# A change to a kernel

A Trainium2 kernel in Tile. Each change is traced through the code before it is run; then its result is given, and at the end why.

## The inputs

From the reference program:

~~~python
D_MODEL = 2048
BATCH = 1
SEQ = 256
DEPTH = 1
MOBA_HEADS = 8
MOBA_HEAD_DIM = 128
MOBA_WIDTH = MOBA_HEADS * MOBA_HEAD_DIM
MOBA_BLOCK = 256
MOBA_TOPK = 3
MOBA_Q_CHUNK = 64
PARTIAL_ROPE_DIM = MOBA_HEAD_DIM // 4
MLA_HEADS = 8
MLA_NOPE_DIM = 128
MLA_ROPE_DIM = 64
MLA_V_DIM = 128
MLA_Q_RANK = 512
MLA_KV_RANK = 256
MLA_WIDTH = MLA_HEADS * MLA_V_DIM
MLA_Q_BLOCK = 128
ROPE_THETA = 500000.0
D_FF = -(-8 * D_MODEL // (3 * 256)) * 256
EPS = 1e-6
N_BRANCHES = 2
IN_SIZES = (MOBA_WIDTH, MOBA_WIDTH, MOBA_WIDTH, MLA_Q_RANK, MLA_KV_RANK, MLA_ROPE_DIM, N_BRANCHES * D_MODEL)
IN_COLS = sum(IN_SIZES)
kernel_name = "hybrid_moba_mla_gated_block"
_drawn_inputs = setup_inputs
def setup_inputs(seed: int = 0) -> dict:
    key = jax.random.key(seed)
    ks = jax.random.split(key, 17)
    def dense(k, shape, fan_in):
        return jax.random.normal(k, shape, jnp.float32) * (fan_in ** -0.5)
    def gain(k, shape):
        return 1.0 + 0.02 * jax.random.normal(k, shape, jnp.float32)
    L = DEPTH
    return {
        "x": jax.random.normal(ks[0], (BATCH, SEQ, D_MODEL), jnp.float32),
        "positions": jnp.broadcast_to(jnp.arange(SEQ, dtype=jnp.int32), (BATCH, SEQ)),
        "attn_norm": gain(ks[1], (L, D_MODEL)),
        "w_in": dense(ks[2], (L, D_MODEL, IN_COLS), D_MODEL),
        "q_norm": gain(ks[3], (L, MLA_Q_RANK)),
        "w_uq": dense(ks[4], (L, MLA_Q_RANK, MLA_HEADS * (MLA_NOPE_DIM + MLA_ROPE_DIM)), MLA_Q_RANK),
        "kv_norm": gain(ks[5], (L, MLA_KV_RANK)),
        "w_ukv": dense(ks[6], (L, MLA_KV_RANK, MLA_HEADS * (MLA_NOPE_DIM + MLA_V_DIM)), MLA_KV_RANK),
        "w_branch_a": dense(ks[7], (L, MOBA_WIDTH, D_MODEL), MOBA_WIDTH),
        "w_branch_b": dense(ks[8], (L, MLA_WIDTH, D_MODEL), MLA_WIDTH),
        "w_out": dense(ks[9], (L, D_MODEL, D_MODEL), D_MODEL),
        "ffn_norm": gain(ks[10], (L, D_MODEL)),
        "w_gate": dense(ks[11], (L, D_MODEL, D_FF), D_MODEL),
        "w_up": dense(ks[12], (L, D_MODEL, D_FF), D_MODEL),
        "w_down": dense(ks[13], (L, D_FF, D_MODEL), D_FF),
        "final_norm": gain(ks[14], (D_MODEL,)),
    }
def setup_inputs(seed=0):
    import zlib
    import numpy as np
    out = dict(_drawn_inputs(seed))
    spreads = {}
    factors = {'attn_norm': 8.0, 'q_norm': 8.0, 'kv_norm': 8.0, 'ffn_norm': 3.927, 'final_norm': 2.786}
    for name, (base, spread) in spreads.items():
        noise = np.random.default_rng([zlib.crc32(name.encode()), seed]).standard_normal(out[name].shape)
        drawn = base * np.exp(spread * noise) if base else spread * noise
        out[name] = __import__('jax').numpy.asarray(drawn.astype(out[name].dtype))
    for name, factor in factors.items():
        out[name] = (out[name] * factor).astype(out[name].dtype)
    return out
~~~

## The kernel

This version passes the check below. Parts that the changes do not touch are left out, as marked.

~~~python
import math
from contextlib import ExitStack
import numpy as np
import concourse.bass as bass
import concourse.tile as tile
from concourse import mybir
from concourse._compat import with_exitstack
from concourse.masks import make_identity
F32 = mybir.dt.float32
F32R = mybir.dt.float32r
I32 = mybir.dt.int32
AF = mybir.ActivationFunctionType
OP = mybir.AluOpType
P = 128
NT = 2
S = NT * P
D = 2048
DFF = 5632
HEADS = 8
QR, KVR, ROPE = 512, 256, 64
THETA = 500000.0
EPS = 1e-6
BIG = -3.0e38
SC_A = 128 ** -0.5
SC_B = 192 ** -0.5
CQ0 = 3 * 1024
CKV0 = CQ0 + QR
GA0 = CKV0 + KVR + ROPE
GB0 = GA0 + D
RAWS = 4
AHEAD = 3
START = 8
TAIL = 4
TSLOTS = 33
RAWS2 = 2
SEVEN_FIRST = "1 5 2 3 6 4 7 a20 a22 a30 a32 b20 b22 b30 b32"
BETWEEN = "1 a20 5 2 a22 3 6 a30 4 7 a32 b20 b22 b30 b32"
DOWN = "a20 a22 a30 a32 1 5 a40 2 3 a42 6 4 7 b20 b22 b30 b32 b40 b42"
def _inv2pi_parts():
    from fractions import Fraction
    digits = "0.15915494309189533576888376337251436203445964574045644874766734405889679763422653509"
    r = Fraction(digits)
    parts = []
    for _ in range(5):
        e = math.floor(math.log2(float(abs(r))))
        q = Fraction(2) ** (e - 10)
        c = q * (r // q)
        parts.append(float(c))
        r -= c
    return parts
@with_exitstack
def block_kernel(ctx: ExitStack, tc, x, positions, attn_norm, w_in, q_norm, w_uq, kv_norm, w_ukv,
                 w_branch_a, w_branch_b, w_out, ffn_norm, w_gate, w_up, w_down, final_norm,
                 inv_freq, out):
    nc = tc.nc
    ctx.enter_context(tc.manual_schedule())
    consts = ctx.enter_context(tc.tile_pool(name="consts", bufs=1))
    rawp = ctx.enter_context(tc.tile_pool(name="raw", bufs=RAWS))
    splitp = ctx.enter_context(tc.tile_pool(name="split", bufs=AHEAD + 1))
    tpool = ctx.enter_context(tc.tile_pool(name="big", bufs=TSLOTS))
    attn_ctx = ctx.enter_context(ExitStack())
    work = attn_ctx.enter_context(tc.tile_pool(name="work", bufs=2))
    psum = ctx.enter_context(tc.tile_pool(name="psum", bufs=4, space=bass.MemoryType.PSUM))
    def const(shape, name, dt=F32):
        return consts.tile(shape, dt, name=name)
    def acon(shape, name, dt=F32):
        return work.tile(shape, dt, name=name, tag=name, bufs=1)
    def big(shape, name, dt=F32):
        assert int(np.prod(shape[1:])) == 1024
        return tpool.tile(shape, dt, name=name, tag="T")
    def tps(shape, name, tag="tp"):
        return psum.tile(shape, F32, name=name, tag=tag)
# ... lines 73 to 77 left out
    def load_x(c0, n, eng):
        eng.dma_start(xt[c0 // 512][:, :, c0 % 512:c0 % 512 + n],
                      x[:, c0:c0 + n].rearrange("(t p) n -> p t n", p=P))
# ... lines 81 to 87 left out
    invf = const([P, 32], "invf")
    gcol = {"attn": 0, "q": 0, "kv": 4, "ffn": 6}
    def load_gain(key, g):
        n = g.shape[0] // P
        nc.sync.dma_start(grow[key != "attn"][gcol[key]:gcol[key] + n, :], g.rearrange("(k p) -> k p", p=P))
# ... lines 93 to 100 left out
    def gains(i):
        g = gT[i] = const([P, P], f"gT{i}")
        gps = tps([P, P], f"gps{i}")
        nc.tensor.transpose(gps, grow[i], ident)
        nc.vector.tensor_copy(g, gps)
    def gain(key, k):
        return gT[key != "attn"][:, gcol[key] + k: gcol[key] + k + 1]
    L = {}
    def rstd(ss, n, name, apart=False):
        v, r, t = [const([P, NT], name + x) for x in ("_v", "", "_t")]
        def root():
            nc.vector.tensor_reduce(out=v, in_=ss, axis=mybir.AxisListType.X, op=OP.add)
            nc.vector.tensor_scalar(v, v, 1.0 / n, EPS, op0=OP.mult, op1=OP.add)
            if apart:
                later(1, lambda: nc.scalar.activation(t, v, AF.Sqrt))
            else:
                nc.scalar.activation(t, v, AF.Sqrt)
        def invert():
            nc.vector.reciprocal(r, t)
            nc.vector.tensor_mul(t, r, r)
            nc.vector.tensor_mul(t, t, v)
            nc.vector.tensor_scalar(t, t, -0.5, 1.5, op0=OP.mult, op1=OP.add)
            nc.vector.tensor_mul(r, r, t)
        L[name[5:] + "_v"] = v
        return r, root, invert
    junk = const([P, 512], "junk", mybir.dt.bfloat16)
    def sumsq(src, acc):
        nc.scalar.activation(junk[:, :src.shape[-1]], src, AF.Square, accum_out=acc)
    def split_out(src, hi, lo, scale=None):
        if scale is None:
            nc.scalar.copy(hi, src)
            nc.vector.tensor_sub(lo, src, f32(hi))
        else:
            nc.scalar.mul(hi, src, scale)
            nc.vector.scalar_tensor_tensor(lo, src, scale, f32(hi), op0=OP.mult, op1=OP.subtract)
    def transpose4(nat, hi, lo, name, key=None, k0=0, nk=4, j0=0, first=False):
        for j in range(j0, nk, 2):
            tp = tps([P, 2, S], f"{name}_tp{j}")
            for k in range(2):
                for t in range(NT):
                    nc.tensor.transpose(tp[:, k, t * P:(t + 1) * P],
                                        nat[:, t, (j + k) * P:(j + k + 1) * P], ident)
            if key is None:
                split_out(tp, hi[:, j:j + 2, :], lo[:, j:j + 2, :])
            else:
                gk = [gain(key, k0 + j + k) for k in range(2)]
                for k in range(2):
                    if first:
                        nc.vector.tensor_scalar(hi[:, j + k, :], tp[:, k, :], gk[k], None, op0=OP.mult)
                    else:
                        nc.scalar.mul(hi[:, j + k, :], tp[:, k, :], gk[k])
                for k in range(2):
                    nc.vector.scalar_tensor_tensor(lo[:, j + k, :], tp[:, k, :], gk[k], f32(hi[:, j + k, :]),
                                                   op0=OP.mult, op1=OP.subtract)
    def spread(d, nat, hi, lo, name, key=None, k0=0):
        for i in range(2):
            later(d + i, lambda i=i: transpose4(nat, hi, lo, name, key, k0, 2 * i + 2, 2 * i))
    def turned(nat, F, name, j, key=None, k0=0, tag="tp"):
        tp = tps([P, 2, S], f"{name}_tp{j}", tag)
        for k in range(2):
            for t in range(NT):
                nc.tensor.transpose(tp[:, k, t * P:(t + 1) * P], nat[:, t, (j + k) * P:(j + k + 1) * P], ident)
        if key is None:
            nc.scalar.copy(F[:, j:j + 2, :], tp)
        else:
            for k in range(2):
                nc.scalar.mul(F[:, j + k, :], tp[:, k, :], gain(key, k0 + j + k))
    def cut(F, name):
        hi, lo = [big([P, 4, S], name + x, F32R) for x in "hl"]
        nc.scalar.copy(hi, F)
        nc.vector.tensor_sub(lo, F, f32(hi))
        return hi, lo
    def row_sums(F0, F1, name):
        q = [big([P, 2, 4, P], f"{name}q{i}") for i in range(2)]
        o = [[big([P, 2, 4, P], f"{name}q{i}{x}", F32R) for x in "hl"] for i in range(2)]
        a11, a12, a21, a22 = F0[:, :, 0:P], F1[:, :, 0:P], F0[:, :, P:S], F1[:, :, P:S]
        v = nc.vector
        def add():
            v.tensor_add(q[0][:, 0], a21, a22)
            v.tensor_sub(q[0][:, 1], q[0][:, 0], a11)
            v.tensor_sub(q[1][:, 0], a11, a21)
            v.tensor_sub(q[1][:, 1], a12, q[0][:, 1])
        def finish():
            for i in range(2):
                nc.scalar.copy(o[i][0], q[i])
                v.tensor_sub(o[i][1], q[i], f32(o[i][0]))
        return o, add, finish
    def rope(o1, o2, x1, x2, c, s, shape, name):
        ts = [work.tile(shape, F32, name=f"{name}_{i}", tag=f"rope{i}", bufs=1) for i in range(4)]
        nc.vector.tensor_mul(ts[0], x1, c)
        nc.vector.tensor_mul(ts[1], x2, s)
        nc.vector.tensor_mul(ts[2], x2, c)
        nc.vector.tensor_mul(ts[3], x1, s)
        nc.vector.tensor_sub(o1, ts[0], ts[1])
        nc.vector.tensor_add(o2, ts[2], ts[3])
    rt = {}
    def rope_tables():
# ... lines 198 to 214 left out
        def angles():
            v.tensor_copy(posf, posi)
            for t in range(NT):
                v.tensor_scalar(a[:, t, :], invf, posf[:, t:t + 1], None, op0=OP.mult)
            v.tensor_copy(ah, a)
            v.tensor_sub(al, a, ahf)
        def products():
            for i, (src, j) in enumerate([(ahf, 0), (ahf, 1), (ahf, 2), (al, 0), (al, 1)]):
                v.tensor_scalar(f[:, i], src, c[j], None, op0=OP.mult)
            v.tensor_copy(n_i, scr[:, 0:320])
            v.tensor_copy(n_f, n_i)
            v.tensor_sub(scr[:, 0:320], scr[:, 0:320], n_f)
        def sums():
            v.tensor_add(acc, fl[:, 2], fl[:, 4])
            for src, j in ((ahf, 3), (ahf, 4), (al, 2), (al, 3)):
                v.scalar_tensor_tensor(acc, src.rearrange("p t f -> p (t f)"), c[j], acc, op0=OP.mult, op1=OP.add)
            for i in (1, 3, 0):
                v.tensor_add(acc, acc, fl[:, i])
        def wrap():
            v.tensor_scalar(scr[:, 704:768], acc, 0.25, None, op0=OP.add)
            v.tensor_copy(ti, tf)
            v.tensor_copy(tn, ti)
            v.tensor_sub(tf, tf, tn)
        def fold():
            for op, back in ((OP.is_gt, OP.subtract), (OP.is_lt, OP.add)):
                v.tensor_scalar(tn, tf, 0.5 if op == OP.is_gt else -0.5, None, op0=op)
                v.tensor_tensor(tf, tf, tn, op=back)
            v.tensor_scalar(tf, tf, 0.49999997, -0.49999997, op0=OP.min, op1=OP.max)
        def sines():
            nc.scalar.activation(sc.rearrange("p a t f -> p (a t f)"), tf, AF.Sin, scale=2.0 * math.pi)
            for i in range(2):
                v.tensor_copy(sa[:, i], sc[:, i].rearrange("p t (f two) -> p t f two", two=2)[:, :, :, 0])
        return [angles, products, sums, wrap, fold, sines]
    jobs = []
    def job(w, kt, lhs, done, name):
        jobs.append(dict(w=w, kt=kt, n=w.shape[1], lhs=lhs, done=done, name=name))
    def pair(w, kt, ops, begin, name, order):
        jobs.append(dict(w=w, kt=kt, ops=ops, begin=begin, name=name, order=order))
    later_q = {}
    now = [0]
    def later(d, fn):
        later_q.setdefault(now[0] + d, []).append(fn)
    def lhs_of(tiles_hi, tiles_lo):
        return lambda kt, t: (tiles_hi[kt // 4][:, kt % 4, t * P:(t + 1) * P],
                              tiles_lo[kt // 4][:, kt % 4, t * P:(t + 1) * P])
    ssx = const([P, NT, 4], "ssx")
    xh = [big([P, 4, S], f"xh{c}", F32R) for c in range(4)]
    xl = [big([P, 4, S], f"xl{c}", F32R) for c in range(4)]
    R = {}
    def x_piece(i):
        c, j = divmod(i, 2)
        transpose4(xt[c], xh[c], xl[c], f"xT{c}", "attn", 4 * c, 2 * j + 2, 2 * j, first=i == 0)
    def x_squares(c):
        for t in range(NT):
            sumsq(xt[c][:, t, :], ssx[:, t, c:c + 1])
    xlhs = lhs_of(xh, xl)
    win = lambda c0, n: w_in[:, c0:c0 + n]
    def scaled(ps, nat, r, eng="v"):
        for t in range(NT):
            if eng == "v":
                nc.vector.tensor_scalar(nat[:, t], ps[t], r[:, t:t + 1], None, op0=OP.mult)
            else:
                nc.scalar.mul(nat[:, t], ps[t], r[:, t:t + 1])
    R["x"], x_root, x_invert = rstd(ssx, D, "rstd_x")
# ... lines 279 to 281 left out
    def cq_done(ps):
        nat = big([P, NT, 512], "cq")
        L["cqh"], L["cql"] = [big([P, 4, S], n, F32R) for n in ("cqh", "cql")]
        def leave():
            scaled(ps, nat, R["x"])
            for t in range(NT):
                sumsq(nat[:, t, :], ssq[:, t])
        later(3, leave)
        spread(6, nat, L["cqh"], L["cql"], "cqT", "q")
        later(6, q_root)
        later(8, q_invert)
# ... lines 293 to 302 left out
        def rotate():
            rope(krn[:, :, 0:32], krn[:, :, 32:64], a[:, :, 0:32], a[:, :, 32:64], rt["cos"], rt["sin"],
                 [P, NT, 32], "krope")
            for i in range(2):
                nc.scalar.copy(krs[:, :, 0, i, :], krn)
            for i in range(2):
                nc.vector.tensor_sub(krs[:, :, 1, i, :], krn, f32(krs[:, :, 0, 0, :]))
        def turn():
            tp = tps([P, 2, S], "kr_tp")
            for l in range(2):
                for t in range(NT):
                    nc.tensor.transpose(tp[:, l, t * P:(t + 1) * P],
                                        f32(krs[:, t, l]).rearrange("p i d -> p (i d)"), ident)
            nc.scalar.copy(kr, tp)
# ... lines 317 to 322 left out
    def gate_done(key, c):
        def done(ps):
            nat = gates[key, c] = big([P, NT, 512], f"g{key}{c}")
            scaled(ps, nat, R["x"])
        return done
    def sigmoid(key, c):
        g = gates[key, c]
        nc.scalar.activation(g, g, AF.Sigmoid)
    yT = {}
    PT = [acon([P, 2, 512], f"PT{i}", F32R) for i in range(2)]
    for p in PT:
        nc.gpsimd.memset(f32(p[:, :, 0:P]), 0.0)
    def attention(branch, h, passes, v_of, scale, d1=3, d2=2):
        st = {}
        def stage_s():
            ps = tps([P, NT, S], f"s{branch}{h}")
# ... lines 339 to 342 left out
            s = work.tile([P, 384], F32, name=f"sm{branch}{h}", tag="s")
            mx = work.tile([P, NT], F32, name=f"mx{branch}{h}", tag="mx")
            rs = work.tile([P, NT], F32, name=f"rs{branch}{h}", tag="rs")
            sl = (slice(0, P), slice(P, 384))
            nc.vector.tensor_add(s[:, sl[0]], ps[:, 0, :P], maskf[:, sl[0]])
            for t, src, add in ((0, ps[:, 0, P:], s[:, sl[0]]), (1, ps[:, 1, :], maskf[:, sl[1]])):
                nc.vector.tensor_tensor_reduce(out=s[:, sl[t]], in0=src, in1=add, scale=1.0,
                                               scalar=BIG, op0=OP.add, op1=OP.max, accum_out=mx[:, t:t + 1])
            nc.vector.tensor_scalar(mx, mx, -scale, None, op0=OP.mult)
            for t in range(NT):
                nc.scalar.activation(s[:, sl[t]], s[:, sl[t]], AF.Exp, bias=mx[:, t:t + 1], scale=scale,
                                     accum_out=rs[:, t:t + 1])
            nc.vector.reciprocal(rs, rs)
            for t in range(NT):
                nc.vector.tensor_scalar(s[:, sl[t]], s[:, sl[t]], rs[:, t:t + 1], None, op0=OP.mult)
            st["p"] = s
            later(d1, stage_t)
        def stage_t():
            s = st["p"]
            tp = tps([P, 384], f"pT{branch}{h}")
            for i, j in enumerate((2, 0, 1)):
                nc.tensor.transpose(tp[:, i * P:(i + 1) * P], s[:, j * P:(j + 1) * P], ident)
            pt = st["pt"] = PT[h % 2]
            split_out(tp, pt[:, 0, P:512], pt[:, 1, P:512])
            later(d2, stage_y)
        def stage_y():
            yp = tps([P, S], f"y{branch}{h}")
            pt = st["pt"]
            i = 0
            for kt in range(NT):
                vh, vl = v_of(kt)
                r = slice(256, 512) if kt == 0 else slice(0, 256)
                for l, q in ((vh, 0), (vl, 0), (vh, 1)):
                    nc.tensor.matmul(yp, lhsT=l, rhs=pt[:, q, r], start=i == 0, stop=i == 5)
                    i += 1
            yh, yl = yT[branch]
            split_out(yp, yh[h // 4][:, h % 4, :], yl[h // 4][:, h % 4, :])
        stage_s()
    def scores(t, lh, ll, k):
        if t == 0:
            return [(l, k[:, :, 0:P]) for l in (lh, ll)]
        return [(lh, k[:, 0]), (lh, k[:, 1]), (ll, k[:, 0])]
    def new_y(b):
        yT[b] = ([big([P, 4, S], f"y{b}h{i}", F32R) for i in range(2)],
                 [big([P, 4, S], f"y{b}l{i}", F32R) for i in range(2)])
    def uq_done(c):
        def done(ps):
# ... lines 390 to 393 left out
            qrn = work.tile([P, NT, 2, ROPE], F32, name=f"qrn{c}", tag="qrn", bufs=1)
            qrs = work.tile([P, NT * 2, 2, ROPE], F32R, name=f"qrs{c}", tag="qrs", bufs=1)
# ... lines 396 to 399 left out
            def rotate():
                for t in range(NT):
                    cs = rt["cos"][:, t, None, :].to_broadcast([P, 2, 32])
                    sn = rt["sin"][:, t, None, :].to_broadcast([P, 2, 32])
                    rope(qrn[:, t, :, 0:32], qrn[:, t, :, 32:64], hv[:, t, :, 128:160], hv[:, t, :, 160:192],
                         cs, sn, [P, 2, 32], f"qrope{c}{t}")
                flat = qrn.rearrange("p t h d -> p (t h) d")
                split_out(flat, qrs[:, :, 0], qrs[:, :, 1])
            def nope_T():
                tp = tps([P, 2, S], f"qn_tp{c}")
                for j in range(2):
                    for t in range(NT):
                        nc.tensor.transpose(tp[:, j, t * P:(t + 1) * P], nat[:, t, j * 192:j * 192 + P], ident)
                split_out(tp, qn[:, 0], qn[:, 1])
            def rope_T():
                tp = tps([P, 2, S], f"qr_tp{c}")
                for j in range(2):
                    for t in range(NT):
                        nc.tensor.transpose(tp[:, j, t * P:(t + 1) * P],
                                            f32(qrs[:, 2 * t + j]).rearrange("p l d -> p (l d)"), ident)
                nc.scalar.copy(qr, tp)
            later(2, nope_T)
            later(4, rotate)
            later(6, rope_T)
        return done
    def ukv_done(c):
        def done(ps):
            kn = work.tile([P, NT, 2, P], F32, name=f"kn{c}", tag="kn", bufs=1)
# ... lines 428 to 435 left out
            def go():
                tp = tps([P, 2, S], f"kn_tp{c}")
                for j in range(2):
                    for t in range(NT):
                        nc.tensor.transpose(tp[:, j, t * P:(t + 1) * P], kn[:, t, j, :], ident)
                split_out(tp, kT[:, 0], kT[:, 1])
# ... lines 442 to 444 left out
            for j in range(2):
                later(7 + 3 * j, lambda j=j: mla_head(c, j))
        return done
    def mla_head(c, j):
        qn, kn, qr, kr, v = L["qn", c], L["kn", c], L["qr", c // 2][:, c % 2], L["kr"], L["v", c]
        def passes(t):
            q = slice(t * P, (t + 1) * P)
            rope_part = [(qr[:, j, q], kr[:, :, 0:P])] if t == 0 else [(qr[:, j, q], kr[:, l]) for l in range(2)]
            return scores(t, qn[:, 0, j, q], qn[:, 1, j, q], kn[:, :, j]) + rope_part
        attention("b", 2 * c + j, passes,
                  lambda kt: (v[:, 0, kt, j * P:(j + 1) * P], v[:, 1, kt, j * P:(j + 1) * P]), SC_B)
    def qk_done(key, c):
        def done(ps):
# ... lines 458 to 460 left out
            def rotate(t):
                cs = rt["cos_a"][:, t, None, :].to_broadcast([P, 4, 16])
                sn = rt["sin_a"][:, t, None, :].to_broadcast([P, 4, 16])
                rope(hv[:, t, :, 0:16], hv[:, t, :, 16:32], hv[:, t, :, 0:16], hv[:, t, :, 16:32],
                     cs, sn, [P, 4, 16], f"{key}rope{c}{t}")
            if key == "q":
                T = L[key, c] = [big([P, 4, S], f"{key}T{l}{c}", F32R) for l in "hl"]
            else:
                T = L[key, c] = [big([P, 2, 2, S], f"{key}T{i}{c}", F32R) for i in range(2)]
            for t in range(NT):
                later(4 + t, lambda t=t: rotate(t))
            if key == "q":
                spread(7, nat, T[0], T[1], f"{key}T{c}")
            else:
                for i in range(2):
                    later(7 + i, lambda i=i: transpose4(nat[:, :, 256 * i:], T[i][:, 0], T[i][:, 1],
                                                        f"{key}T{c}{i}", nk=2))
        return done
    def v_done(c):
        def done(ps):
            hi, lo = L["va", c] = [big([P, NT, 512], f"va{l}{c}", F32R) for l in "hl"]
            for t in range(NT):
                split_out(ps[t], hi[:, t], lo[:, t], R["x"][:, t:t + 1])
            if c == 0:
                new_y("a")
            for j in range(4):
                later(2 + 4 * j, lambda j=j: moba_head(c, j))
        return done
    def moba_head(c, j):
        (qh, ql), kt, (vh, vl) = L["q", c], L["k", c], L["va", c]
        def passes(t):
            q = slice(t * P, (t + 1) * P)
            return scores(t, qh[:, j, q], ql[:, j, q], kt[j // 2][:, :, j % 2])
        attention("a", 4 * c + j, passes,
                  lambda kt: (vh[:, kt, j * P:(j + 1) * P], vl[:, kt, j * P:(j + 1) * P]), SC_A)
    def wb_done(c):
        def done(ps):
            g = gates["b", c]
            for t in range(NT):
                nc.vector.tensor_mul(g[:, t], ps[t], g[:, t])
        return done
    mF, mop = {}, {}
    hop, hF, aF, aop = {}, {}, {}, {}
    ssh = const([P, NT, 4], "ssh")
    ssf = const([P, NT, 4], "ssf")
    R["h"], h_root, h_invert = rstd(ssh, D, "rstd_h", True)
    R["h0"], h0_root, h0_invert = rstd(ssh[:, :, 0:1], 512, "rstd_h0", True)
    hs = const([P, NT], "hs")
    def wa_done(c):
        def done(ps):
            a, b = gates["a", c], gates["b", c]
            for t in range(NT):
                nc.vector.tensor_mul(a[:, t], ps[t], a[:, t])
            nc.vector.tensor_add(b, a, b)
            if c < 2:
                mF[c] = big([P, 4, S], f"mF{c}")
                for i in range(2):
                    later(2 + i, lambda i=i: turned(b, mF[c], f"mT{c}", 2 * i))
                def ready():
                    mop[c] = cut(mF[c], f"m{c}")
                    if c == 1:
                        mop["s"], add, finish = row_sums(mF[0], mF[1], "m")
                        later(1, add)
                        later(2, finish)
                later(4, ready)
            else:
                mop[c] = [big([P, 4, S], f"m{c}{x}", F32R) for x in "hl"]
                spread(2, b, *mop[c], f"mT{c}")
        return done
    def h_leaves(c, ps, keys):
        h = xt[c]
        for t in range(NT):
            nc.vector.tensor_add(h[:, t], ps[keys[t]], h[:, t])
            sumsq(h[:, t], ssh[:, t, c:c + 1])
        d = (6, 7, 1, 2)[c]
        if c == 0:
            later(2, h0_root)
            later(5, h0_invert)
        st = {}
        def rows():
            st["n"] = big([P, NT, 512], f"hr{c}")
            for t in range(NT):
                nc.scalar.mul(st["n"][:, t], h[:, t], R["h0"][:, t:t + 1])
            hF[c] = big([P, 4, S], f"hF{c}")
        def ready():
            hop[c] = cut(hF[c], f"h{c}")
            if c == 1:
                hop["s"], add, finish = row_sums(hF[0], hF[1], "h")
                later(1, add)
                later(2, finish)
        later(d, rows)
        for i in range(2):
            later(d + 2 + i, lambda i=i: turned(st["n"], hF[c], f"hT{c}", 2 * i, "ffn", 4 * c))
        later(d + 4, ready)
        if c == 3:
            later(1, h_root)
            later(4, h_invert)
            def both():
                nc.vector.tensor_mul(hs, L["h0_v"], R["h0"])
                nc.vector.tensor_mul(hs, hs, R["h"])
            later(5, both)
    def alone(jb, A, B):
        ps, pos = jb["accs"], jb["pos"]
        for u, dst, key in (("P1", A[:, 0], "22"), ("P5", B[:, 1], "12"), ("P6", B[:, 0], "22"), ("P7", A[:, 1], "22")):
            later(pos[u], lambda dst=dst, key=key: nc.scalar.copy(dst, ps[key]))
    def to_residual(jb, j, name):
        A, B = big([P, NT, 512], f"{name}A{j}"), big([P, NT, 512], f"{name}B{j}")
        alone(jb, A, B)
        for i, x in enumerate((A, B)):
            later(jb["pos"]["P7"] + 1 + i, lambda i=i, x=x: nc.vector.tensor_add(xt[2 * j + i], xt[2 * j + i], x))
    def wout_begin(j):
        def begin(jb):
            ps, pos = jb["accs"], jb["pos"]
            to_residual(jb, j, "wo")
            later(pos["a"] + 1, lambda: h_leaves(2 * j, ps, ("11", "21")))
            later(pos["b"], lambda: h_leaves(2 * j + 1, ps, ("12", "22")))
        return begin
    def gu_begin(c):
        def begin(jb):
            ps, pos = jb["accs"], jb["pos"]
            A, B = big([P, NT, 512], f"ga{c}"), big([P, NT, 512], f"up{c}")
            alone(jb, A, B)
            def gate():
                for t, k in enumerate(("11", "21")):
                    nc.vector.tensor_add(A[:, t], ps[k], A[:, t])
                    nc.scalar.activation(A[:, t], A[:, t], AF.Silu, scale=hs[:, t:t + 1])
                for t in range(NT):
                    nc.scalar.mul(A[:, t], A[:, t], hs[:, t:t + 1])
            def up():
                for t, k in enumerate(("12", "22")):
                    nc.vector.tensor_add(B[:, t], ps[k], B[:, t])
                    nc.vector.tensor_mul(A[:, t], A[:, t], B[:, t])
                aF[c] = big([P, 4, S], f"aF{c}")
            later(pos["a"] + 1, gate)
            later(pos["b"], up)
            for i in range(2):
                later(pos["b"] + 3 + i, lambda i=i: turned(A, aF[c], f"aT{c}", 2 * i))
        return begin
    def load_gfin():
        gf = L["gf"] = [big([P, 2, 512], f"gf{i}") for i in range(2)]
        for i in range(2):
            nc.sync.dma_start(gf[i].rearrange("p a b -> p (a b)"),
                              final_norm[i * 1024:(i + 1) * 1024].partition_broadcast(P))
    vf = const([P, NT], "vf")
    o_dram = out.rearrange("(t p) n -> p t n", p=P)
    def dn_begin(j):
        def begin(jb):
            ps, pos = jb["accs"], jb["pos"]
            to_residual(jb, j, "dn")
            def leave(i):
                h = xt[2 * j + i]
                for t in range(NT):
                    nc.vector.tensor_add(h[:, t], ps[("11", "21", "12", "22")[2 * i + t]], h[:, t])
                    sumsq(h[:, t], ssf[:, t, 2 * j + i:2 * j + i + 1])
                later(3, lambda: nc.vector.tensor_mul(h, h, L["gf"][j][:, i, None, :].to_broadcast([P, NT, 512])))
            if j == 0:
                later(pos["a"], lambda: leave(0))
                later(pos["b"], lambda: leave(1))
        return begin
    def begin_norm():
        nc.vector.tensor_reduce(out=vf, in_=ssf[:, :, 0:2], axis=mybir.AxisListType.X, op=OP.add)
        nc.vector.tensor_scalar(vf, vf, EPS * D, None, op0=OP.add)
        nc.scalar.activation(warm, warm, AF.Sqrt)
    def last_slab(t, ps):
        h, sq = xt[2][:, t], ssf[:, t, 2:3]
        nc.vector.tensor_add(h, ps, h)
        sumsq(h, sq)
        nc.vector.tensor_mul(h, h, L["gf"][1][:, 0])
        nc.vector.tensor_add(vf[:, t:t + 1], vf[:, t:t + 1], sq)
    def last_done(t, ps):
        h, g = xt[3], L["gf"][1][:, 1]
        v, r, u, ss = [const([P, n], f"{x}_f{t}") for x, n in (("v", 1), ("r", 1), ("u", 1), ("ss", 2))]
        for i in range(2):
            sl = slice(256 * i, 256 * i + 256)
            nc.vector.tensor_add(h[:, t, sl], ps[:, sl], h[:, t, sl])
            sumsq(h[:, t, sl], ss[:, i:i + 1])
        nc.vector.tensor_scalar(v, ss[:, 0:1], ss[:, 1:2], vf[:, t:t + 1], op0=OP.add, op1=OP.add)
        nc.scalar.activation(u, v, AF.Sqrt, scale=1.0 / D)
        nc.vector.reciprocal(r, u)
        nc.vector.scalar_tensor_tensor(u, r, v, r, op0=OP.mult, op1=OP.mult)
        nc.vector.tensor_scalar(u, u, -0.5 / D, 1.5, op0=OP.mult, op1=OP.add)
        nc.vector.tensor_mul(r, r, u)
        for c in (0, 1, 3, 2):
            hc = xt[c][:, t]
            if c == 0:
                nc.vector.tensor_scalar(hc, hc, r, None, op0=OP.mult)
            elif c == 3:
                nc.vector.scalar_tensor_tensor(hc, hc, r, g, op0=OP.mult, op1=OP.mult)
            else:
                nc.scalar.mul(hc, hc, r)
            nc.sync.dma_start(o_dram[:, t, c * 512:(c + 1) * 512], hc)
    job(win(CQ0, QR), 16, xlhs, cq_done, "cq")
    def gate_job(key, c):
        job(win((GA0 if key == "a" else GB0) + 512 * c, 512), 16, xlhs, gate_done(key, c), f"g{key}{c}")
    gate_job("b", 0)
    job(win(CKV0, KVR + ROPE), 16, xlhs, ckv_done, "ckv")
# ... lines 657 to 660 left out
    for c in range(4):
        job(w_uq[:, 384 * c:384 * (c + 1)], 4,
            lambda kt, t: (L["cqh"][:, kt, t * P:(t + 1) * P], L["cql"][:, kt, t * P:(t + 1) * P]),
            uq_done(c), f"uq{c}")
        job(w_ukv[:, 512 * c:512 * (c + 1)], 2,
            lambda kt, t: (L["ckv"][:, 0, kt, t * P:(t + 1) * P], L["ckv"][:, 1, kt, t * P:(t + 1) * P]),
            ukv_done(c), f"ukv{c}")
        fill[c]()
    job(win(2048, 512), 16, xlhs, v_done(0), "v0")
    ylhs = lambda b: (lambda kt, t: lhs_of(*yT[b])(kt, t))
    for c in range(4):
        job(w_branch_b[:, 512 * c:512 * (c + 1)], 8, ylhs("b"), wb_done(c), f"wb{c}")
    job(win(512, 512), 16, xlhs, qk_done("q", 1), "q1")
    job(win(1536, 512), 16, xlhs, qk_done("k", 1), "k1")
    job(win(2560, 512), 16, xlhs, v_done(1), "v1")
    for c in range(4):
        gate_job("a", c)
    for c in range(4):
        job(w_branch_a[:, 512 * c:512 * (c + 1)], 8, ylhs("a"), wa_done(c), f"wa{c}")
    slabs = lambda w, j: [w[:, 512 * c:512 * (c + 1)] for c in (2 * j, 2 * j + 1)]
    for j in range(2):
        pair(slabs(w_out, j), 16, mop, wout_begin(j), f"wo{j}", (SEVEN_FIRST, BETWEEN)[j])
    for c in range(11):
        pair((w_gate[:, 512 * c:512 * (c + 1)], w_up[:, 512 * c:512 * (c + 1)]), 16, hop, gu_begin(c), f"gu{c}",
             BETWEEN if c else SEVEN_FIRST)
    for j in range(2):
        pair(slabs(w_down, j), 44, aop, dn_begin(j), f"dn{j}", DOWN)
    groups, steps = [], []
    def add_group(w, k0, nk):
        groups.append((w, k0, nk))
        return len(groups) - 1
    def add_step(jb, g, off, mm, pre=None, tag=None):
        steps.append(dict(job=jb, g=g, off=off, mm=mm, src=len(steps), pre=pre,
                          read=off == 2 and tag in ("P1", "P5", "P6", "P7")))
        if tag is not None:
            jb.setdefault("pos", {})[tag] = len(steps) - jb["step0"]
    def normal_lhs(jb, k0, t):
        return lambda k: jb["lhs"](k0 + k, t)
    def block(ops, c, k0, t):
        return lambda k: [x[:, k0 + k, t * P:(t + 1) * P] for x in ops[c]]
    def row_sum(ops, i, k0):
        return lambda k: [x[:, i % 2, k0 + k] for x in ops["s"][i // 2]]
    def pair_steps(jb):
        ops, n = jb["ops"], jb["kt"] // 4
        order = jb["order"].split()
        done = max(int(u[1]) for u in order if u[0] in "ab") + 1
        G = {}
        def get(x, c):
            if (x, c) not in G:
                G[x, c] = add_group(jb["w"][x], 4 * c, 4)
        for u in order:
            for x, c in {"1": ((0, 0), (1, 0)), "5": ((0, 1), (1, 1))}.get(u, (("ab".find(u[0]), int(u[-2:-1] or 0)),)):
                if x >= 0:
                    get(x, c)
        for c in range(done, n):
            get(0, c)
            get(1, c)
        sub = lambda o, x, y: (lambda: nc.vector.tensor_sub(raws[G[o]], raws[G[x]], raws[G[y]]))
        def seven(name, key, src, lhs, pre=None):
            for k0 in (0, 2):
                add_step(jb, G[src], k0, [(key, lhs(k0))], pre if k0 == 0 else None, name)
        def eight(x, c, k0, tag=None):
            keys = ("11", "21") if x == 0 else ("12", "22")
            add_step(jb, G[x, c], k0, [(keys[t], block(ops, c, k0, t)) for t in range(NT)], None, tag)
        A = lambda c, t: (lambda k0: block(ops, c, k0, t))
        S_ = lambda i: (lambda k0: row_sum(ops, i - 1, k0))
        T1, T2 = sub((1, 0), (1, 0), (0, 0)), sub((1, 0), (1, 1), (1, 0))
        T3, T4 = sub((0, 0), (1, 0), (0, 0)), sub((0, 1), (0, 1), (1, 0))
        products = {"1": ("22", (0, 0), A(0, 0), T1), "5": ("12", (1, 0), S_(1)), "2": ("11", (0, 1), A(1, 0), T2),
                    "3": ("12", (1, 1), S_(4), T3), "6": ("22", (1, 0), S_(2), T4), "4": ("21", (0, 1), A(1, 1)),
                    "7": ("22", (0, 0), S_(3))}
        for u in order:
            if u in products:
                seven("P" + u, *products[u])
            else:
                eight("ab".index(u[0]), int(u[1]), int(u[2]), u[0])
        for c in range(done, n):
            for x, k0 in ((0, 0), (0, 2), (1, 0), (1, 2)) if c == n - 1 else ((0, 0), (1, 0), (0, 2), (1, 2)):
                eight(x, c, k0, "ab"[x])
    for jb in jobs:
        jb["step0"] = len(steps)
        if "begin" in jb:
            pair_steps(jb)
            continue
        k0 = 0
        while k0 < jb["kt"]:
            nk = min(2 if len(groups) < 2 else 4, jb["kt"] - k0)
            g = add_group(jb["w"], k0, nk)
            for k in range(k0, k0 + nk, 2):
                add_step(jb, g, k - k0, [(t, normal_lhs(jb, k, t)) for t in range(NT)])
            k0 += nk
    tail = steps[-TAIL:]
    steps[-TAIL:] = [dict(st, mm=st["mm"][t:t + 1]) for t in range(NT) for st in tail]
    step_of = {jb["name"]: jb["step0"] for jb in jobs}
    for s, st in enumerate(steps):
        jb = st["job"]
        for key, _ in st["mm"]:
            jb.setdefault("first", {}).setdefault(key, s)
            jb.setdefault("last", {})[key] = s
    def at(name, d, fn):
        later_q.setdefault(step_of[name] + d, []).append(fn)
    raws, splits, uses = {}, {}, {}
    for s, st in enumerate(steps):
        if st["src"] == s:
            uses[st["g"]] = uses.get(st["g"], 0) + 1
    n_loaded, home = [0], {}
    def load(pool=rawp):
        g = n_loaded[0]
        if g >= len(groups):
            return
        n_loaded[0] += 1
        w, k0, nk = groups[g]
        home[g] = pool
        t = pool.tile([P, 4, 512], F32, name=f"raw{g}", tag="raw")
        v = t[:, :nk, :w.shape[1]]
        nc.sync.dma_start(v, w[k0 * P:(k0 + nk) * P, :].rearrange("(k p) n -> p k n", p=P))
        raws[g] = v
    def split(s):
        if s >= len(steps) or steps[s]["src"] != s:
            return
        st = steps[s]
        g = st["g"]
        if st["pre"]:
            st["pre"]()
        v = raws[g][:, st["off"]:st["off"] + 2, :]
        n = v.shape[-1]
        hi = splitp.tile([P, 2, 512], F32R, name=f"wh{s}", tag="wh")[:, :, :n]
        lo = splitp.tile([P, 2, 512], F32R, name=f"wl{s}", tag="wl")[:, :, :n]
        nc.scalar.copy(hi, v)
        nc.vector.tensor_sub(lo, v, f32(hi))
        splits[s] = (hi, lo)
        uses[g] -= 1
        if uses[g] == 0:
            del raws[g]
            load(home[g])
# ... lines 796 to 805 left out
    nc.sync.dma_start(invf, inv_freq.partition_broadcast(P))
    for key, g in (("q", q_norm), ("kv", kv_norm), ("ffn", ffn_norm)):
        load_gain(key, g)
    gains(0)
    x_piece(0)
    ready = [0]
    def split_until(s):
        while ready[0] <= s:
            split(ready[0])
            ready[0] += 1
    split_until(1)
    for i in range(1, 8):
        at("cq", i - 1, lambda i=i: x_piece(i))
    at("cq", 7, lambda: gains(1))
    angles, products, sums, wrap, fold, sines = rope_tables()
    for name, i, fn in (("gb0", 1, angles), ("gb0", 3, products), ("gb0", 4, sums), ("gb1", 1, wrap),
                        ("gb1", 3, fold), ("gb1", 4, sines)):
        at(name, i, fn)
    for c in range(4):
        at("cq", 3 + c, lambda c=c: x_squares(c))
        at("wb0", c, lambda c=c: sigmoid("b", c))
        at("wa0", c, lambda c=c: sigmoid("a", c))
    at("cq", 8, x_root)
    at("cq", 9, x_invert)
    def close_attention():
        attn_ctx.close()
        more = ctx.enter_context(tc.tile_pool(name="raw2", bufs=RAWS2, reuse_waits="tile"))
        for _ in range(RAWS2):
            load(more)
    at("wa0", 0, close_attention)
    def feed(j, c):
        def go():
            aop[c] = cut(aF[c], f"d{j}_{c}")
        return go
    def feed_sums():
        aop["s"], add, finish = row_sums(aF[0], aF[1], "d")
        add()
        later(2, finish)
    for j in range(2):
        at(f"dn{j}", -4, feed(j, 2))
        at(f"dn{j}", -2, feed(j, 3))
        at(f"dn{j}", 6, feed(j, 4))
        for c in range(5, 11):
            at(f"dn{j}", 26 + 4 * (c - 5) - 4, feed(j, c))
    for i in range(2):
        at("dn0", i, feed(0, i))
    at("dn0", 2, feed_sums)
    at("dn0", 30, load_gfin)
    at("dn1", 40, begin_norm)
    for s, st in enumerate(steps):
        now[0] = s
        jb = st["job"]
        if s == jb["step0"]:
            jb["accs"] = {}
            if "begin" in jb:
                jb["begin"](jb)
        if s >= START:
            split_until(s + AHEAD)
        while later_q.get(s):
            later_q[s].pop(0)()
        later_q.pop(s, None)
        if s < START:
            split_until(s + 2)
        hi, lo = splits[st["src"]]
        n = hi.shape[-1]
        accs = jb["accs"]
        for key, _ in st["mm"]:
            if jb["first"][key] == s:
                accs[key] = psum.tile([P, 512], F32, name=f"acc{s}_{key}", tag="acc")[:, :n]
        for i in range(2):
            for k in range(2):
                for key, lhs in st["mm"]:
                    nc.tensor.matmul(accs[key], lhsT=lhs(k)[i], rhs=hi[:, k],
                                     start=i == 0 and k == 0 and jb["first"][key] == s, stop=False,
                                     skip_group_check="begin" in jb)
        for key, lhs in st["mm"]:
            for k in range(2):
                nc.tensor.matmul(accs[key], lhsT=lhs(k)[0], rhs=lo[:, k], start=False,
                                 stop=(st["read"] or jb["last"][key] == s) and k == 1,
                                 skip_group_check="begin" in jb)
        if "begin" not in jb:
            if jb["last"][1] == s:
                jb["done"](accs)
        elif jb is jobs[-1]:
            for key, _ in st["mm"]:
                if jb["last"][key] == s and key in ("11", "12", "21", "22"):
                    (last_slab if key[1] == "1" else last_done)(int(key[0]) - 1, accs[key])
    for s in sorted(later_q):
        assert not later_q[s], s
_INS = ["x", "positions", "attn_norm", "w_in", "q_norm", "w_uq", "kv_norm", "w_ukv", "w_branch_a", "w_branch_b",
        "w_out", "ffn_norm", "w_gate", "w_up", "w_down", "final_norm"]
def kernel(**inputs):
    import concourse.bacc as _bacc
# ... lines 899 to 907 left out
    for name, a in arrays.items():
        args.append(nc.dram_tensor(name, a.shape, mybir.dt.from_np(a.dtype), kind="ExternalInput").ap())
    args.append(nc.dram_tensor("out_0_dram", (S, D), F32, kind="ExternalOutput").ap())
# ... lines 911 to 915 left out
~~~

## The check

Each version is built for the chip and then run in the instruction-level simulator with its race detector on. The run must end, and the outputs must be finite and agree with the reference within bounds. A version can fail by a data race, a semaphore race, a deadlock, NaN or inf, wrong values, a read of memory that it has not written, or a refusal by the build. The simulator fills memory that was never written with NaN and refuses most reads of bytes that still belong to an earlier tile. Tile gives a tile its slot at its first write; tiles of one tag take their slots in the order in which the code first writes them, while other ready work may be reordered; a deadlock over slots is found when the kernel is built. The race detector takes semaphore waits and drains, with what follows from them, as order. Queue order serves between TensorE's matmuls and transposes, except in the row-tile case below; on another engine it does not order a compute instruction's write after an earlier compute instruction's read, whatever the distance. It also counts as data races, when nothing orders them, two engines on one PSUM bank and 32-partition quadrant, reads included; two matmuls from different row tiles of one tiling mode into one bank and quadrant; and two Pool instructions in which different Q7 cores both read or both write the same 16 partitions, the cores being counted from each operand's start partition. A wait on an engine's compute instruction covers its earlier compute instructions. Most reads of SBUF or PSUM bytes last written under another tensor's name are refused, padding included.

## Change 1, to the kernel above

~~~diff
--- before.py
+++ after.py
@@ -33,9 +33,9 @@
 TAIL = 4
 TSLOTS = 33
 RAWS2 = 2
-SEVEN_FIRST = "1 5 2 3 6 4 7 a20 a22 a30 a32 b20 b22 b30 b32"
-BETWEEN = "1 a20 5 2 a22 3 6 a30 4 7 a32 b20 b22 b30 b32"
-DOWN = "a20 a22 a30 a32 1 5 a40 2 3 a42 6 4 7 b20 b22 b30 b32 b40 b42"
+PLAIN_FIRST = "a00 a02 a10 a12 1 2 5 6 3 4 7 b00 b02 b10 b12"
+BETWEEN = "1 a00 2 5 a02 6 3 a10 4 7 a12 b00 b02 b10 b12"
+DOWN = "a00 a02 a10 a12 a20 a22 1 2 a50 5 6 a52 3 4 7 b00 b02 b10 b12 b20 b22 b50 b52"
 def _inv2pi_parts():
     from fractions import Fraction
     digits = "0.15915494309189533576888376337251436203445964574045644874766734405889679763422653509"
@@ -248,8 +248,8 @@
     jobs = []
     def job(w, kt, lhs, done, name):
         jobs.append(dict(w=w, kt=kt, n=w.shape[1], lhs=lhs, done=done, name=name))
-    def pair(w, kt, ops, begin, name, order):
-        jobs.append(dict(w=w, kt=kt, ops=ops, begin=begin, name=name, order=order))
+    def pair(w, kt, ops, begin, name, region, order):
+        jobs.append(dict(w=w, kt=kt, ops=ops, begin=begin, name=name, region=region, order=order))
     later_q = {}
     now = [0]
     def later(d, fn):
@@ -512,14 +512,14 @@
             for t in range(NT):
                 nc.vector.tensor_mul(a[:, t], ps[t], a[:, t])
             nc.vector.tensor_add(b, a, b)
-            if c < 2:
+            if c >= 2:
                 mF[c] = big([P, 4, S], f"mF{c}")
                 for i in range(2):
                     later(2 + i, lambda i=i: turned(b, mF[c], f"mT{c}", 2 * i))
                 def ready():
                     mop[c] = cut(mF[c], f"m{c}")
-                    if c == 1:
-                        mop["s"], add, finish = row_sums(mF[0], mF[1], "m")
+                    if c == 3:
+                        mop["s"], add, finish = row_sums(mF[2], mF[3], "m")
                         later(1, add)
                         later(2, finish)
                 later(4, ready)
@@ -532,7 +532,7 @@
         for t in range(NT):
             nc.vector.tensor_add(h[:, t], ps[keys[t]], h[:, t])
             sumsq(h[:, t], ssh[:, t, c:c + 1])
-        d = (6, 7, 1, 2)[c]
+        d, e = ((8, 4), (8, 4), (1, 2), (1, 1))[c]
         if c == 0:
             later(2, h0_root)
             later(5, h0_invert)
@@ -544,14 +544,14 @@
             hF[c] = big([P, 4, S], f"hF{c}")
         def ready():
             hop[c] = cut(hF[c], f"h{c}")
-            if c == 1:
-                hop["s"], add, finish = row_sums(hF[0], hF[1], "h")
+            if c == 3:
+                hop["s"], add, finish = row_sums(hF[2], hF[3], "h")
                 later(1, add)
                 later(2, finish)
         later(d, rows)
         for i in range(2):
-            later(d + 2 + i, lambda i=i: turned(st["n"], hF[c], f"hT{c}", 2 * i, "ffn", 4 * c))
-        later(d + 4, ready)
+            later(d + e + i, lambda i=i: turned(st["n"], hF[c], f"hT{c}", 2 * i, "ffn", 4 * c))
+        later(d + e + 2, ready)
         if c == 3:
             later(1, h_root)
             later(4, h_invert)
@@ -679,12 +679,12 @@
         job(w_branch_a[:, 512 * c:512 * (c + 1)], 8, ylhs("a"), wa_done(c), f"wa{c}")
     slabs = lambda w, j: [w[:, 512 * c:512 * (c + 1)] for c in (2 * j, 2 * j + 1)]
     for j in range(2):
-        pair(slabs(w_out, j), 16, mop, wout_begin(j), f"wo{j}", (SEVEN_FIRST, BETWEEN)[j])
+        pair(slabs(w_out, j), 16, mop, wout_begin(j), f"wo{j}", (2, 3), (PLAIN_FIRST, BETWEEN)[j])
     for c in range(11):
         pair((w_gate[:, 512 * c:512 * (c + 1)], w_up[:, 512 * c:512 * (c + 1)]), 16, hop, gu_begin(c), f"gu{c}",
-             BETWEEN if c else SEVEN_FIRST)
+             (2, 3), BETWEEN if c else PLAIN_FIRST)
     for j in range(2):
-        pair(slabs(w_down, j), 44, aop, dn_begin(j), f"dn{j}", DOWN)
+        pair(slabs(w_down, j), 44, aop, dn_begin(j), f"dn{j}", (3, 4), DOWN)
     groups, steps = [], []
     def add_group(w, k0, nk):
         groups.append((w, k0, nk))
@@ -703,32 +703,33 @@
     def pair_steps(jb):
         ops, n = jb["ops"], jb["kt"] // 4
         order = jb["order"].split()
-        done = max(int(u[1]) for u in order if u[0] in "ab") + 1
+        r0, r1 = jb["region"]
+        done = max([r1] + [int(u[1]) for u in order if u[0] in "ab"]) + 1
         G = {}
         def get(x, c):
             if (x, c) not in G:
                 G[x, c] = add_group(jb["w"][x], 4 * c, 4)
         for u in order:
-            for x, c in {"1": ((0, 0), (1, 0)), "5": ((0, 1), (1, 1))}.get(u, (("ab".find(u[0]), int(u[-2:-1] or 0)),)):
+            for x, c in {"1": ((0, r0), (1, r0)), "2": ((0, r1), (1, r1))}.get(u, (("ab".find(u[0]), int(u[-2:-1] or 0)),)):
                 if x >= 0:
                     get(x, c)
         for c in range(done, n):
             get(0, c)
             get(1, c)
         sub = lambda o, x, y: (lambda: nc.vector.tensor_sub(raws[G[o]], raws[G[x]], raws[G[y]]))
-        def seven(name, key, src, lhs, pre=None):
-            for k0 in (0, 2):
-                add_step(jb, G[src], k0, [(key, lhs(k0))], pre if k0 == 0 else None, name)
+        def seven(name, key, src, lhs, *pre):
+            for k0, before in zip((0, 2), (*pre, None, None)):
+                add_step(jb, G[src], k0, [(key, lhs(k0))], before, name)
         def eight(x, c, k0, tag=None):
             keys = ("11", "21") if x == 0 else ("12", "22")
             add_step(jb, G[x, c], k0, [(keys[t], block(ops, c, k0, t)) for t in range(NT)], None, tag)
         A = lambda c, t: (lambda k0: block(ops, c, k0, t))
         S_ = lambda i: (lambda k0: row_sum(ops, i - 1, k0))
-        T1, T2 = sub((1, 0), (1, 0), (0, 0)), sub((1, 0), (1, 1), (1, 0))
-        T3, T4 = sub((0, 0), (1, 0), (0, 0)), sub((0, 1), (0, 1), (1, 0))
-        products = {"1": ("22", (0, 0), A(0, 0), T1), "5": ("12", (1, 0), S_(1)), "2": ("11", (0, 1), A(1, 0), T2),
-                    "3": ("12", (1, 1), S_(4), T3), "6": ("22", (1, 0), S_(2), T4), "4": ("21", (0, 1), A(1, 1)),
-                    "7": ("22", (0, 0), S_(3))}
+        T1, T2 = sub((1, r0), (1, r0), (0, r0)), sub((1, r0), (1, r1), (1, r0))
+        T3, T4 = sub((0, r0), (1, r0), (0, r0)), sub((0, r1), (0, r1), (1, r0))
+        products = {"1": ("22", (0, r0), A(r0, 0), T1), "2": ("11", (0, r1), A(r1, 0)), "5": ("12", (1, r0), S_(1)),
+                    "6": ("22", (1, r0), S_(2), lambda: (T2(), T3()), T4), "3": ("12", (1, r1), S_(4)),
+                    "4": ("21", (0, r1), A(r1, 1)), "7": ("22", (0, r0), S_(3))}
         for u in order:
             if u in products:
                 seven("P" + u, *products[u])
@@ -737,6 +738,7 @@
         for c in range(done, n):
             for x, k0 in ((0, 0), (0, 2), (1, 0), (1, 2)) if c == n - 1 else ((0, 0), (1, 0), (0, 2), (1, 2)):
                 eight(x, c, k0, "ab"[x])
+        jb["pos"]["a"] = max(jb["pos"][u] for u in ("a", "P2", "P4", "P7"))
     for jb in jobs:
         jb["step0"] = len(steps)
         if "begin" in jb:
@@ -838,18 +840,19 @@
             aop[c] = cut(aF[c], f"d{j}_{c}")
         return go
     def feed_sums():
-        aop["s"], add, finish = row_sums(aF[0], aF[1], "d")
+        aop["s"], add, finish = row_sums(aF[3], aF[4], "d")
         add()
         later(2, finish)
     for j in range(2):
-        at(f"dn{j}", -4, feed(j, 2))
-        at(f"dn{j}", -2, feed(j, 3))
-        at(f"dn{j}", 6, feed(j, 4))
-        for c in range(5, 11):
-            at(f"dn{j}", 26 + 4 * (c - 5) - 4, feed(j, c))
+        at(f"dn{j}", -4, feed(j, 0))
+        at(f"dn{j}", -2, feed(j, 1))
+        at(f"dn{j}", 0, feed(j, 2))
+        at(f"dn{j}", 7, feed(j, 5))
+        for c in range(6, 11):
+            at(f"dn{j}", 30 + 4 * (c - 6) - 4, feed(j, c))
     for i in range(2):
-        at("dn0", i, feed(0, i))
-    at("dn0", 2, feed_sums)
+        at("dn0", 1 + i, feed(0, 3 + i))
+    at("dn0", 3, feed_sums)
     at("dn0", 30, load_gfin)
     at("dn1", 40, begin_norm)
     for s, st in enumerate(steps):
~~~

### Trace

1. The diff, in order:
- The order strings become `PLAIN_FIRST`, a new `BETWEEN` and a new `DOWN`. These set the sequence of products, PSUM `acc` use and raw-group loads.
- `pair` gains `region`.
- `wa_done` moves the F32/`cut`/`row_sums` path to c = 2, 3. c = 0, 1 take `spread`. Both use tag T and tp banks.
- `h_leaves` gets new delays (d, e), and its row sums come from `hF[2], hF[3]`.
- The `pair` calls pass (2, 3), or (3, 4) for dn.
- `pair_steps` takes indices r0, r1. T2 and T3 run before P6's first half and T4 before its second half. P2 and P3 lose their pre. `pos["a"]` becomes a maximum.
- Feeds: 0, 1, 2, 5, 6..10 run per dn, 3 and 4 once, and sums come from `aF[3], aF[4]`.

2. Is the algebra intact? Write B11=(0,r0), B12=(1,r0), B21=(0,r1), B22=(1,r1).
- P1 = A11·B11 goes to "22". T1 makes (1,r0) = B12−B11.
- P2 = A12·B21 goes to "11", with B21 still raw. P5 = (A21+A22)·T1 goes to "12".
- Before P6, T2 = B22−T1 overwrites (1,r0). T3 = T2−B11 = B22−B12 then overwrites (0,r0), which P1 has finished with.
- P6 = S2·T2 goes to "22". T4 = B21−T2 goes to (0,r1) after P2.
- P3 = S4·B22 goes to "12", P4 = A22·T4 to "21", and P7 = S3·T3 to "22".
- The sums come out as C11=P1+P2, C12=P1+P6+P5+P3, C22=P1+P6+P7+P5 and C21=P1+P6+P7+P4. The extras in A and B from `alone` supply P1, P1+P6, P5 and P1+P6+P7.

3. Does T4, now on P6's second half, meet a deleted raw or a half-changed one? `split` calls `st["pre"]()` before `uses[g] -= 1`, so (1,r0), with 4 uses (P5 and P6), is present. T4 only reads it. P6's first half splits offsets 0 and 1 after T2, and its second half splits 2 and 3, both T2 data. (1,r1) is read by T2 before its only uses, in P3. `zip((0, 2), (*pre, None, None))` gives (T1, None), (None, None) or (T2+T3, T4) as intended.

4. Are partial sums read before other data enters?
- PLAIN steps: a00..a12 at 0-3, P1 4-5, P2 6-7, P5 8-9, P6 10-11, P3 12-13, P4 14-15, P7 16-17, b 18-21.
- "22" is read at 6 (next written at 10), at 12 (next at 16) and at 18. The later queue runs before step 18's matmul b00. "12" is read at 10 and next written at 12.
- BETWEEN: P1 0-1, a00 2, P2 3-4, P5 5-6, a02 7, P6 8-9, P3 10-11, a10 12, P4 13-14, P7 15-16, a12 17, b 18-21. The reads at 2, 7, 10 and 17 each precede the next write.
- DOWN: P1 6-7, P5 11-12, P6 13-14, P7 20-21, b00 22. The reads are at 8, 13, 15 and 22.
- No b block touches "12" or "22" before P1 or P5, and each first write has `start`. The Trainium skill's PSUM page says a start clears the bits of its whole bank. Each acc is 2 KiB, a bank of its own, so a late start of "12" cannot clear "11".

5. Is "11"/"21" complete when read? In PLAIN the last a unit ends at 4, which alone would make `h_leaves` read at 5. `jb["pos"]["a"] = max(...)` lifts it to 18, so the read is at 19. The residual add of A is also at 19, but `to_residual` queues it first, so `sumsq` sees the full h. B is added at 20 and leaves at 22. BETWEEN has a=18 and P7=17. DOWN has a=48 from the c=10 tags.

6. Acc slots, 4: wo0 steps 0-3 take two tiles, then "22" and "12". The "12"/"22" pair of one job is read at offset 22, which is the next job's step 0, ahead of its matmuls in code. gu0 and dn0 take two tiles at step 0 and BETWEEN takes one. "11" and "21" were read at 19, so slots are available.

7. Raw groups, 6 slots after `close_attention`.
- PLAIN loads (0,0),(0,1),(0,2),(1,2),(0,3),(1,3),(1,0),(1,1). The first six are resident at step 0, and T2 needs the sixth.
- BETWEEN loads (0,2),(1,2),(0,0),(0,3),(1,3),(0,1),(1,0),(1,1). T2 needs the fifth, a10 the sixth, and the release after a02 brings (1,0).
- DOWN loads (0,0),(0,1),(0,2),(0,3),(1,3),(0,4),(1,4),(0,5). (1,4) and (0,5) arrive by the releases of (0,0) and (0,1). At P6 five are live and the sixth slot is (1,0). No key is missing and no load waits on itself.

8. Are the operands ready?
- wo0: `wa_done(0/1)` spreads two and three steps later, well before. wa2's cut falls at wa3+3. wa3's turned is at wo0+1 and +2, ready at 3, sums at 4 and 5. P1 at 4 uses block 2, P2 at 6 block 3, P5 at 8 S1.
- h: c=0 leaves at wo0+19, and h0_invert is at +24. rows is at +27, turned at +31 and +32, cut at +33 (wo1+11). c=1 is cut at wo1+14. c=2 is called at wo1+19: rows 20, turned 22 and 23, cut gu0+2. c=3 is called at gu0+0: rows 1, turned 2 and 3, cut 4, add 5, finish 6.
- gu0 reads h0 and h1 at 0-3, h2 at 4, h3 at 6 and sums at 8. `both` writes hs at gu0+5, and the gate reads it at 19.

9. dn feeds: feed 0 is at −4, 1 at −2, 2 at 0 (used at 4), 3 at dn0+1, 4 at +2. Sums are at 3 and 5 (P1 at 6, P5 at 11), 5 at 7 (used at 10), and 6 at 26 (used at 30). For dn1, `aop[3]`, `aop[4]` and "s" stay from dn0, while `aF[3]` and `aF[4]` are last read at dn0+3. aF[10] is turned at dn0+3 and +4, and its cut comes at 42.

10. Could 33 T slots run out? Where xt lives is in omitted lines; counting it as 4 T tiles is the cautious case.
- gu10+18: xt 4, h0/h1 4, aF 10, A and B 2, feed0 2, making 22; feed1 makes 24.
- dn0+3: 4 + aF 11 + A 1 + d0..d4 10 + q 2 = 28.
- dn0+5: 4 + aF 9 + 10 + q 2 + sums 4 = 29.
- dn0+7: q is gone and d5 added, 29. With A it is 30, and with B at 13 it is 31.
- dn0+48: 4 + aF 9 + d3, d4 and sums 8 + gf 2 + d10 2 + feeds 0 and 1 4 = 29.
- As a rough guess, wo1 reaches about 26. All are under 33, so no first write waits on a later read.

11. Row sums: `row_sums(F2, F3)` gives S1..S4 with a11 and a21 from the r0 tile, matching A(r0,·) and A(r1,·). The d sums use aF[3] and aF[4] with region (3, 4). They agree.

12. The dn1 tail keeps its last four steps (a, a, b, b of c=10), so the `TAIL` rewrite and the `last_slab`/`last_done` triggers are unchanged. `begin_norm` at dn1+40 comes after leave(1) at dn1+0.

13. No fault was found. The riskiest new access is the PLAIN read of "11"/"21", closed by the new `pos["a"]` line. Next is T4 on (0,r1) after P2, closed by the split order. A pass is forecast, with the remaining doubt in slot behaviour that rests on omitted allocations.

Verdict before the run: it passes the check (chance of passing: 88 in 100).

### Result

The version passed the check. It also gave the right result on a Trainium2 chip.

## Why change 1 passed

A near version read memory that it had not written, or went out of bounds:

~~~text
RuntimeError: Attempt to read data for sbuf tensor ga0_5145 (id: 826) accessed memory that's potentially conflicting with
  - woB0_4448 (line 70, id: 701)
~~~

From that version to this one:

~~~diff
--- before.py
+++ after.py
@@ -739,4 +739,5 @@
             for x, k0 in ((0, 0), (0, 2), (1, 0), (1, 2)) if c == n - 1 else ((0, 0), (1, 0), (0, 2), (1, 2)):
                 eight(x, c, k0, "ab"[x])
+        jb["pos"]["a"] = max(jb["pos"][u] for u in ("a", "P2", "P4", "P7"))
     for jb in jobs:
         jb["step0"] = len(steps)
~~~

The easiest place to break was the moment when "11" and "21" leave. `wout_begin` and `gu_begin` queue that at `pos["a"] + 1`. `SEVEN_FIRST` put all a-blocks after the seven products, so `pos["a"]` was 18. In `PLAIN_FIRST` they fill steps 0 to 3, so the tag alone gives 4.

In gu0, `gate` would then run at step 5. Its `nc.vector.tensor_add(A[:, t], ps[k], A[:, t])` reads A before `alone` first copies into it at `pos["P1"]` = 6. This fits the near run: gu0's A is named `ga0`, and its slot's bytes were still those of `woB0`, so the read was refused. The gate tile of the same name is made before wo0, so the message's ga0, with an id above woB0's, is likely gu0's.

By the code, wo0 would also leave at 5, before P2, P4 and A are in. The message does not show that.

`jb["pos"]["a"] = max(...)` restores 18, so both run at 19, after the P7 copy at 18 and, in wo0, behind the residual add of A queued earlier for 19. In BETWEEN (18) and DOWN (48) the maximum changes nothing. The deciding rule, from the message and the check, is that a tile's bytes must be written under its own name before most reads, such as this `tensor_add`.

The trace in hindsight. The forecast was right. Step 5 decided it: it recomputed 4 against 18 and named the `max` line. It followed only `h_leaves`. Step 8 has gu0's gate read hs at 19, but no step names the gate's read of A, which by the code is where the near run was refused.

Step 10 is false at dn0+48: "aF 9" should be 8, since aF[0] has its last read at dn0+46, so the total is 28, not 29. Its "wo1 reaches about 26" is a guess and too high, since by the code wo1 peaks at 19, and counting xt as four T tiles rests on left-out lines. The pass settles the slot doubt of step 13: the build found no deadlock over slots.

To carry over. When a reordering of accumulation blocks moves the step from which an early read is timed, recompute that step for each order and compare it with the last partial product and with the first write of every tile the read uses.
